# A change to a kernel

A Trainium2 kernel in raw Bass. Each change is traced through the code before it is run; then its result is given, and at the end why.

## The inputs

From the reference program:

~~~python
D_MODEL = 1024
BATCH = 1
SEQ = 512
DEPTH = 2
GRID_W = 64
CTX_LEN = 256
D_MIX = D_MODEL
BRANCH_W = D_MIX // 2
A_HEADS = 8
A_QK = BRANCH_W // (2 * A_HEADS)
A_V = 2 * A_QK
CONV_W = 3
C_HEADS = 8
C_HEAD_DIM = BRANCH_W // C_HEADS
NA_KH = 8
NA_KW = 16
D_GROUPS = 8
D_GROUP_W = BRANCH_W // D_GROUPS
Q_BLOCK = 128
ROPE_BASE = 10000.0
EPS = 1e-6
N_EVEN = (DEPTH + 1) // 2
N_ODD = DEPTH // 2
EVEN_IN = 8 * BRANCH_W
ODD_IN = 6 * BRANCH_W
N_MIXERS = 2
N_ATTN_LAYERS = (DEPTH + 1) // 2
N_SGU_LAYERS = DEPTH // 2
N_HEADS = 16
N_KV_HEADS = 4
HEAD_DIM = 64
Q_PER_KV = N_HEADS // N_KV_HEADS
WINDOW = 128
BLOCK = 128
Q_DIM = N_HEADS * HEAD_DIM
KV_DIM = N_KV_HEADS * HEAD_DIM
QKV_DIM = Q_DIM + 2 * KV_DIM
ALIBI_MAX_BIAS = 8.0
CHUNK = 128
SGU_HALF = 3 * D_MODEL
N_SGU_GROUPS = 8
SGU_GROUP_DIM = SGU_HALF // N_SGU_GROUPS
D_FF = 2816
CONV_WIDTH = 3
_drawn_inputs = setup_inputs
def setup_inputs(seed=0):
    out = dict(first_inputs(seed))
    for name, value in second_inputs(seed + 1).items():
        if name != "x":
            out[name + "_2"] = value
    return out
def setup_inputs(seed=0):
    import zlib
    import numpy as np
    out = dict(_drawn_inputs(seed))
    spreads = {}
    factors = {'lam_a': 8.0,
     'rpb_c': 6.061,
     'sgu_ln_g_2': 4.099,
     'sgu_ln_b_2': 8.0,
     'sgu_b_s_2': 2.931,
     'ffn_conv_b_2': 3.935}
    for name, (base, spread) in spreads.items():
        noise = np.random.default_rng([zlib.crc32(name.encode()), seed]).standard_normal(out[name].shape)
        drawn = base * np.exp(spread * noise) if base else spread * noise
        out[name] = __import__('jax').numpy.asarray(drawn.astype(out[name].dtype))
    for name, factor in factors.items():
        out[name] = (out[name] * factor).astype(out[name].dtype)
    return out
~~~

## The kernel

This version passes the check below. Parts that the changes do not touch are left out, as marked.

~~~python
import math
from contextlib import ExitStack
import numpy as np
import concourse.bass as bass
from concourse import mybir
from concourse.alu_op_type import AluOpType as ALU
ACT = mybir.ActivationFunctionType
AX = mybir.AxisListType.X
F32 = mybir.dt.float32
F32R = mybir.dt.float32r
ds = bass.ds
P = 128
D = 1024
KT = D // P
TX, TC = 512, 256
TA = TX + TC
WORK = 32768
RING = 3
A_HEADS, A_QK = 8, 32
# ... lines 20 to 26 left out
EPS = 1e-6
# ... lines 28 to 30 left out
def _params():
    at = 0
# ... lines 33 to 47 left out
FIRST, WIDTH_OF = {}, []
# ... lines 49 to 52 left out
def build_kernel(nc, dram, out):
    with ExitStack() as ctx:
# ... lines 55 to 61 left out
        whi = sb("whi", [P, RING, 2048])
        ring_at = (nc.sbuf_base + 31) // 32 * 32
        raw = sb("raw", [P, RING, 2048])
        wlo = nc.alloc_sbuf_tensor_at("wlo", [P, RING, 2048], F32, offset=ring_at)
        mats = sb("mats", [P, 4, P])
        ident, ones, blk, rot = (mats[:, i, :] for i in range(4))
        wave = sb("wave", [P, 2, 512])
# ... lines 69 to 73 left out
        root = sb("root", [P, 6])
# ... lines 75 to 77 left out
        eps = sb("eps", [P, 1])
        bq8 = sb("bq8", [P, 8])
        lam4 = sb("lam4", [P, 4])
# ... lines 81 to 84 left out
        hroot = nc.alloc_sbuf_tensor_at("hroot", [P, 4, 6, 2], F32, offset=temp_at + 4 * 1600)
# ... lines 86 to 91 left out
        stat = sb("stat", [P, 96])
        ps = ctx.enter_context(nc.psum_tensor("ps", [P, 8, 512], F32))
        def place(name, at, shape, dtype=F32):
            return nc.alloc_sbuf_tensor_at(name, [P, *shape], dtype, offset=work_at + 4 * at)
        def parts(name, at, shape):
            return place(name, at, shape, F32R)
        def par(name, i, n=1):
            return pc[:, ds(PARAMS[name][0] + i, n)]
        h1hi, h1lo = parts("h1hi", 0, [KT, TA]), parts("h1lo", 6144, [KT, TA])
        cx = place("ctx", 12288, [KT, TC])
        A0 = 14336
# ... lines 103 to 108 stand in the diff
        sgb = place("sgb", A0 + 17000, [TA])
        y1, y1c = place("y1", A0, [KT, TX]), place("y1c", A0 + 16384, [KT, TC])
        mod_w = [place("mod_w0", 0, [6, 2048]), place("mod_w1", A0, [6, 2048])]
# ... lines 112 to 118 stand in the diff
        oq, ok = place("oq", A0, [4, TX]), place("ok", A0 + 2048, [4, TA])
        ov = place("ov", A0 + 5120, [6, 512])
        ogn, ogd, oud, oot = (place(k, A0 + 8192 + i * 2048, [4, TX]) for i, k in enumerate(("ogn", "ogd", "oud", "oot")))
        o1hi, o1lo = parts("o1hi", 0, [KT, TX]), parts("o1lo", 4096, [KT, TX])
        dft = place("dft", 0, [2, 4, TX])
        four = place("four", 4096, [4, 1024])
        bias_t = [place(f"bias_t{i}", 10240 + i * 960, [15, 64]) for i in range(2)]
        h2hi, h2lo = parts("h2hi", 0, [KT, TX]), parts("h2lo", 4096, [KT, TX])
        y2, ywo = place("y2", 0, [KT, TX]), place("ywo", 8192, [KT, TX])
# ... lines 128 to 136 left out
        ESTK, OSTK, SSTK = ([(FIRST[k] + 1 + i) % RING for i in range(2)] for k in ("out0", "out1", "wo"))
        sq = [temp[:, i * TA:(i + 1) * TA] for i in range(2)]
        acc = temp[:, 2 * TA:3 * TA]
# ... lines 140 to 142 left out
        rx, rc, sums = ps[:, 7, :], ps[:, 6, TC:2 * TC], ps[:, 6, 48:54]
# ... lines 144 to 147 left out
        panel_done = sem("panel_done")
        params_in, consts_in, x_in, out_done = sem("params_in"), sem("consts_in"), sem("x_in"), sem("out_done")
# ... lines 150 to 155 left out
        NORM = {k: i for i, k in enumerate(NORMS)}
# ... lines 157 to 170 left out
        n_hi = {k: sem(f"{k}_hi") for k in NORMS if "pre" in k}
        n_ok = {k: sem(f"{k}_done") for k in NORMS}
        e_free, zed, cb_in, sg_in, b_free = (sem(n) for n in ("e_free", "z_made", "cb_copied",
                                                              "gate_b_made", "b_made"))
        rot_mm, rot_done = sem("rotated"), sem("rope_done")
# ... lines 176 to 183 stand in the diff
        o_free = sem("odd_free")
        fo = {k: sem(f"fourier_{k}") for k in ("const", "half", "copied", "full", "out")}
        y_free = {k: sem(f"{k}_free") for k in ("out0", "out1", "wo", "ffn0_out", "sgu_out", "ffn1_out")}
        v_free, kdup = sem("v_copied"), sem("k_doubled")
        alibi_ready, dist_in = sem("alibi_ready"), sem("dist_in")
        swa_even = sem("swa_even_heads")
        sa = {k: sem(f"swa_{k}") for k in ("scores", "negmax", "exp", "probs", "transposed",
                                           "copied", "pv", "out", "hi", "lo", "mixed")}
        ff = [{k: sem(f"ffn{i}_{k}") for k in ("scaled", "tap", "taps", "gelu", "gated")} for i in range(2)]
# ... lines 193 to 201 stand in the diff
            sp.dma_start(x[:], dram["xT"]).then_inc(x_in, 16)
            sp.dma_start(cx[:], dram["ctxT"]).then_inc(x_in, 16)
            sp.dma_start(mats[:], dram["mats"]).then_inc(params_in, 16)
            def load(phase, k, n):
                if n >= RING:
                    sp.wait_ge(panel_done, n - RING + 1)
                sp.dma_start(raw[:, n % RING, 0:WIDTH_OF[n]], dram[phase][k, :, :])\
# ... lines 209 to 218 left out
            sp.dma_start(wave[:], dram["wave"]).then_inc(consts_in, 16)
            sp.dma_start(small[:], dram["dft64"]).then_inc(consts_in, 16)
            sp.dma_start(mask64[:], dram["mask64"]).then_inc(consts_in, 16)
            for e in range(2, 16):
                load("even", e, e)
                if e in MOD1_AFTER:
                    m = MOD1_AFTER.index(e)
                    if m:
                        sp.wait_ge(mod_used, 12 + m)
                    sp.dma_start(mraw[:], dram["mod1"][m, :, :]).then_inc(mod1_in, 16)
            sp.wait_ge(mod_used, 24)
            sp.dma_start(wst[:], dram["wsT"]).then_inc(late_in, 16)
            sp.dma_start(bsb[:], dram["bs"]).then_inc(late_in, 16)
            for phase, count, width in PHASES[1:]:
                p0 = FIRST[phase]
# ... lines 234 to 240 stand in the diff
                        sp.wait_ge(sa["scores"], 16)
                    load(phase, k, n)
            for kt in range(KT):
                sp.wait_ge(n_ok["ffnpost1"], kt + 1)
                sp.dma_start(out[:, kt, :], x[:, kt, :]).then_inc(out_done, 16)
            sp.wait_ge(out_done, 16 * KT)
        @block.tensor
        def _(pe):
            def r(ap):
                return ap.bitcast(F32R)
# ... lines 251 to 262 left out
            def feature_panel(n, banks, cbank, hi, lo, kts=range(KT)):
# ... lines 264 to 269 left out
                last.then_inc(panel_done, 1)
            def paced_panel(n, banks, cbank, hi, lo, parts_made, kts=range(KT)):
# ... lines 272 to 281 left out
                last.then_inc(panel_done, 1)
            def paced_pair(n, hi, lo, parts_made):
                pe.wait_ge(split_done, n + 2)
                for kt in range(KT):
                    pe.wait_ge(parts_made, kt + 1)
                    for i in range(2):
                        for j in range(2):
                            last = x_part(n + i, 2 * i + j, j, kt, hi, lo, kt == 0, kt == KT - 1)
                        if kt == KT - 1:
                            last.then_inc(panel_done, 1)
# ... lines 292 to 327 left out
            def mod_columns(layer, k):
                pe.wait_ge(mod_rows, 12 * layer + k + 1)
                for j in range(2):
                    at = 64 * layer + 4 * k + 2 * j
# ... lines 332 to 346 left out
            def sums_added(key):
# ... lines 348 to 350 left out
                column_sums(sq[1], range(4), False, True).then_inc(n_mm, 1)
            def spread(key, tiles):
# ... lines 353 to 357 left out
            def ctx_sums(i):
# ... lines 359 to 361 left out
                column_sums(sq[1], range(4, 6), False, True).then_inc(c_mm, 1)
# ... lines 363 to 368 left out
            def transposed(o, in_):
                return pe.transpose(o, in_, ident)
# ... lines 371 to 381 left out
            def even_panel(e):
                s = e % 2
                if e in (4, 6, 8):
                    pe.wait_ge(e_free, e)
                elif e >= 10:
                    pe.wait_ge((zed, b_free)[s], (e - 8) // 2)
                elif e in (2, 3):
                    pe.wait_ge(e_free, e - 1)
                if e in (4, 5):
                    token_panel(e, 3 * s, 6, h1hi, h1lo)
                elif e == 0:
                    paced_panel(e, (0, 1), 4, h1hi, h1lo, n_ok["pre0"])
                else:
                    feature_panel(e, (2 * s, 2 * s + 1), 4 + s, h1hi, h1lo)
            even_panel(0)
            even_panel(1)
            pe.wait_ge(mod_ready, 2)
            for k in range(8, 12):
# ... lines 400 to 411 stand in the diff
            def stacked_product(o, slot, q_at, width, k_at, n):
# ... lines 413 to 470 stand in the diff
                    last = pe.matmul(ps[:, 4, 16 * t + 2 * c:16 * t + 2 * c + 2], sq[t % 2][:, c * P:(c + 1) * P],
                                     blk[:, 0:P:64], start=True, stop=True)
                last.then_inc(ea["sums"], 1)
            for t in range(4):
                pe.wait_ge(ea["inverse"], t + 1)
                if t >= 2:
                    pe.wait_ge(ea["normed"], t - 1)
# ... lines 478 to 482 left out
                last.then_inc(ea["spread"], 1)
# ... lines 484 to 519 left out
            last.then_inc(panel_done, 1)
# ... lines 521 to 618 left out
            def swa_scores(u):
# ... lines 620 to 622 left out
                k0 = 0 if n else P
# ... lines 624 to 727 left out
        def _(act):
            order = [0, 0]
            def step(ins):
                order[1] += 1
                ins.then_inc(act_order, 1)
                act.wait_ge(act_order, order[0] + order[1])
            def tell(ins, done, value):
                ins.then_inc(done, 1)
                act.wait_ge(done, value)
            def copy(o, in_, func=ACT.Identity, **kw):
                return act.activation(o, in_, func, **kw)
# ... lines 739 to 753 left out
            def norm_root(key, tiles=range(4)):
                act.wait_ge(n_mm, 2 * NORM[key] + 1)
                tell(copy(root[:, tiles[0]:tiles[-1] + 1], sums[:, tiles[0]:tiles[-1] + 1], ACT.Sqrt, bias=eps[:, 0:1],
                          scale=1.0 / D), n_rt, 2 * NORM[key] + 1)
# ... lines 758 to 760 left out
            def hi_parts(key, hi, layer, ctx_too):
                for kt in range(KT):
                    full = sq[kt % 2]
# ... lines 764 to 767 left out
            def scaled_parts(key, after, gain):
                for kt in range(KT):
                    act.wait_ge(n_ok[after], kt + 1)
                    copy(h2hi[:, kt, :], x[:, kt, :], scale=gain(kt)).then_inc(n_hi[key], 1)
# ... lines 772 to 776 left out
            def mod_row(layer, k):
# ... lines 778 to 781 left out
                copy(rows[k % 2], mod_bank(layer, k)).then_inc(mod_rows, 1)
# ... lines 783 to 797 left out
            def features_out(n, s, o, co, func=ACT.Identity, scale=1.0):
                act.wait_ge(panel_done, n + 1)
                step(copy(co, ps[:, 4 + s, :].rearrange("p (j n) -> p j n", j=2), func, scale=scale))
                return copy(o, ps[:, 2 * s:2 * s + 2, :], func, scale=scale)
            for e in range(8):
                s = e % 2
                if e // 2 == 2:
                    act.wait_ge(panel_done, e + 1)
# ... lines 806 to 818 left out
            for j in range(4):
                e = 8 + 2 * j
                act.wait_ge(panel_done, e + 1)
                step(copy(eob[:, j, TX:TA], ps[:, 4, 0:TC]))
                tell(copy(eob[:, j, 0:TX], ps[:, 0, :]), cb_in, j + 1)
                mod_row(1, MOD1_AFTER.index(e))
                act.wait_ge(panel_done, e + 2)
                if j:
                    act.wait_ge(b_free, j)
                step(copy(sgb[:, TX:TA], ps[:, 5, TC:2 * TC], ACT.Silu))
                tell(copy(sgb[:, 0:TX], ps[:, 3, :], ACT.Silu), sg_in, j + 1)
# ... lines 830 to 899 stand in the diff
                    n, s = FIRST[phase] + k, k % 2
                    act.wait_ge(panel_done, n + 1)
                    for j in range(2):
                        kw = dict(bias=par(bias, 2 * k + j)) if bias else {}
                        square(norm, 2 * k + j, ps[:, 2 * s + j, :], **kw)
                    if bias:
                        step(copy(dst[:, 2 * k, 0:TX], ps[:, 2 * s, :], bias=par(bias, 2 * k)))
                        last = copy(dst[:, 2 * k + 1, 0:TX], ps[:, 2 * s + 1, :], bias=par(bias, 2 * k + 1))
# ... lines 908 to 911 left out
            for k in range(4):
                n, s = FIRST["out0"] + k, k % 2
                if k < 3:
                    act.wait_ge(panel_done, n + 1)
# ... lines 916 to 919 left out
                if k == 3:
                    copy(y1[:, 6:8, 0:TX], ps[:, 2:4, :]).then_inc(y_free["out0"], 1)
                    norm_root("post0")
                    act.wait_ge(panel_done, n + 1)
# ... lines 924 to 934 left out
            def odd_out(k):
                b, s = k // 2, k % 2
                act.wait_ge(panel_done, FIRST["odd"] + k + 1)
                if b == 3:
                    at = (2, 5)[s]
                    last = copy(ov[:, :, s * 256:(s + 1) * 256].rearrange("p (b t) n -> p b t n", t=2),
                                ps[:, at:at + 3, :].rearrange("p b (t n) -> p b t n", t=2))
                else:
                    at = ((0, 2), (4, 0), (2, 0), None, (0, 2), (4, 0))[b][s]
# ... lines 944 to 988 left out
            def odd_exp(u):
# ... lines 990 to 992 left out
                scr = ps[:, 2 * (u % 2):2 * (u % 2) + 2, :].rearrange("p b n -> p (b n)")
                act.activation(oprob[u % 4][:, :], scr[:, 0:TA], ACT.Exp, bias=stat[:, 8 + u % 4:9 + u % 4],
                               accum_out=stat[:, 16 + u % 4:17 + u % 4]).then_inc(oa["exp"], 1)
# ... lines 996 to 1022 left out
            for k in range(5):
                act.wait_ge(q_scaled, k + 1)
                dst = sq8[:, 2 * k:2 * k + 2, :] if k < 4 else sk2[:]
                for j in range(2):
                    ins = copy(dst[:, j, :], dst[:, j, :],
                               bias=bq8[:, 2 * k + j:2 * k + j + 1] if k < 4 else par("b_qkv", 8 + j),
                               scale=0.125 if k < 4 else 1.0)
# ... lines 1030 to 1034 left out
            def swa_exp(u):
                k0 = 0 if u % 4 else P
# ... lines 1037 to 1040 left out
                for q in range(4):
                    act.activation(
                        sprob[u % 4][:, q, k0:256],
                        ps[:, 2 * (u % 2) + q // 2, q % 2 * 256 + k0:q % 2 * 256 + 256], ACT.Exp,
                        bias=stat[:, 32 + o + q:33 + o + q], accum_out=stat[:, 48 + o + q:49 + o + q])\
                        .then_inc(sa["exp"], 1)
                copy(stat[:, 64 + o:68 + o], stat[:, 64 + o:68 + o], ACT.Exp).then_inc(sa["exp"], 1)
            def swa_copy(u):
# ... lines 1049 to 1051 left out
                k0 = 0 if u % 4 else 1
# ... lines 1053 to 1140 left out
        def _(dve):
            order = [0, 0]
            def step(ins):
                order[1] += 1
                ins.then_inc(dve_order, 1)
                dve.wait_ge(dve_order, order[0] + order[1])
            def tell(ins, done, value):
                ins.then_inc(done, 1)
                dve.wait_ge(done, value)
            def split_at(n):
                if n < N_PANELS:
                    slot, width = n % RING, WIDTH_OF[n]
# ... lines 1153 to 1175 left out
            def pre_norm(key, ctx_too, hi, lo, mul, shift):
                dve.wait_ge(n_mm, 2 * NORM[key] + 2)
                per = 2 if ctx_too else 1
                def low(kt):
                    full = sq[kt % 2]
# ... lines 1181 to 1187 left out
                for kt in range(KT):
                    full = sq[kt % 2]
# ... lines 1190 to 1216 left out
            def normed(key, y, kt, mul):
# ... lines 1218 to 1220 left out
            def post_norm(key, y, copied, mul):
                norm_inverse(key)
                dve.wait_ge(y_free[copied], KT if y is y2 else 4)
# ... lines 1224 to 1226 left out
            def post_then_scaled(post, y, copied, mul, pre, gain):
# ... lines 1228 to 1233 left out
                dve.wait_ge(y_free[copied], KT if y is y2 else 4)
# ... lines 1235 to 1251 left out
            def modulation(layer, a, b, count):
                cols = ps[:, 6, 64 * layer:64 * layer + 48].rearrange("p (k c) -> p k c", c=2)
# ... lines 1254 to 1265 left out
            input_scale(0)
            pre_norm("pre0", True, h1hi, h1lo, lambda kt, c: amul[:, kt, c:c + 1],
                     lambda kt, c: modc[0][:, kt, c:c + 1])
            for n in range(2, 4):
                split_at(n)
# ... lines 1271 to 1284 stand in the diff
                step(dve.tensor_scalar(ycv[:, 0:769], zpad[:, 1:770], cw[1], None, ALU.mult))
                for a in (0, 2):
                    step(dve.scalar_tensor_tensor(out=ycv[:, 0:769], in0=zpad[:, a:a + 769], scalar=cw[a],
                                                  in1=ycv[:, 0:769], op0=ALU.mult, op1=ALU.add))
                dve.wait_ge(sg_in, j + 1)
                step(dve.tensor_tensor(sgb[:, TX:TA], sgb[:, TX:TA], ps[:, 5, 0:TC], ALU.mult))
# ... lines 1291 to 1350 stand in the diff
                dve.tensor_copy(hwide[:, t, :, :].rearrange("p c (a n) -> p c a n", a=2),
                                hroot[:, t, :, :].unsqueeze(3).broadcast_to([P, 6, 2, 64])).then_inc(ea["inverse"], 1)
            for t in range(2, 4):
                split_tensor(h1hi, h1lo, np.s_[:, 4 + t, :], eob[:, t, :], ea["mixed"], t + 1)
            for t in range(4):
                dve.wait_ge(ea["spread"], t + 1)
# ... lines 1357 to 1360 left out
                split_tensor(h1hi, h1lo, np.s_[:, t, :], ega[:, t, :], ea["mixed"], t + 5)
# ... lines 1362 to 1396 left out
            dve.wait_ge(panel_done, FIRST["odd"] + 12)
            step(dve.memset(sq[0], 0.0))
            for s in range(2):
                other = 64 - 64 * s
                dve.tensor_copy(wlo[other:other + 64, OSTK[s], TA:2 * TA].bitcast(F32R), sq[0][other:other + 64, :])\
                    .then_inc(oa["zeroed"], 1)
            for f in range(4):
                dve.wait_ge(fo["full"], f + 1)
                tell(dve.tensor_tensor(ogd[:, f, :], ogd[:, f, :], ps[:, 4 + f, :], ALU.mult), fo["out"], f + 1)
            def odd_max(u):
# ... lines 1407 to 1413 left out
                scr = ps[:, b:b + 2, :].rearrange("p b n -> p (b n)")
# ... lines 1415 to 1429 left out
                split_tensor(o1hi, o1lo, np.s_[:, 4 + t, :], ogd[:, t, :], oa["mixed"], t + 1)
            for t in range(4):
                step(dve.tensor_tensor(oot[:, t, :], oot[:, t, :], ogn[:, t, :], ALU.mult))
                split_tensor(o1hi, o1lo, np.s_[:, t, :], oot[:, t, :], oa["mixed"], t + 5)
# ... lines 1434 to 1461 left out
            def swa_max(u):
                g, n = u // 4, u % 4
                k0 = 0 if n else P
                o = 4 * (u % 4)
                dve.wait_ge(sa["scores"], u + 1)
                scr = ps[:, 2 * (u % 2):2 * (u % 2) + 2, :].rearrange("p b (q n) -> p (b q) n", q=2)[:, :, k0:256]
# ... lines 1468 to 1477 left out
                    split_tensor(h2hi, h2lo, np.s_[:, t, :], so[:, t, :], sa["mixed"], t + 1)
            swa_max(0)
            swa_max(1)
            for u in range(16):
                if u + 2 < 16:
                    swa_max(u + 2)
                k0 = 0 if u % 4 else P
# ... lines 1485 to 1554 left out
            dve.wait_ge(sg["root"], 1)
# ... lines 1556 to 1563 left out
            def mix(k):
                s = k % 2
                for j in range(2):
# ... lines 1567 to 1574 left out
                    mixed = ps[:, 4 + 2 * s + j, :].rearrange("p (c n) -> p c n", c=4)
# ... lines 1576 to 1580 left out
            for k in range(12):
                split_at(p0 + k + 2)
                dve.wait_ge(panel_done, p0 + k + 1)
# ... lines 1584 to 1594 left out
        def _(pool):
            pool.wait_ge(late_in, 32)
            pool.affine_select(out=wst[:], in_=wst[:], compare_op=ALU.is_ge, fill=0.0, base=0,
                               pattern=[[0, SG_GROUPS], [1, P]], channel_multiplier=-1).then_inc(sg["ws"], 1)
            def lo_part(done, count, hi, full, out):
# ... lines 1600 to 1614 stand in the diff
                v = bias_t[h % 2][:]
                pool.tensor_tensor(v, v, mask64[:].unsqueeze(1).broadcast_to([P, 15, 64]), ALU.add)\
                    .then_inc(oa["bias"], 1)
                pool.wait_ge(oa["bias"], h + 1)
                a, s, t = h % 2 * 64, h % 2, h // 2
                pool.wait_ge(oa["hi"], 3 * (h + 1))
                lo_part(oa["lo"], 2 * h + 1, whi[a:a + 64, OSTK[s], 0:TX], oq[a:a + 64, t, :],
                        whi[64 - a:128 - a, OSTK[s], 0:TX])
                lo_part(oa["lo"], 2 * h + 2, wlo[a:a + 64, OSTK[s], 0:TA], ok[a:a + 64, t, :],
# ... lines 1624 to 1630 left out
            for g in range(KV_HEADS):
                s = g % 2
                pool.wait_ge(sa["hi"], 3 * (g + 1))
                for half in range(2):
                    r0, r1, cols = 64 * half, 64 - 64 * half, slice(half * 1024, half * 1024 + 1024)
# ... lines 1636 to 1638 left out
def _constants():
# ... lines 1640 to 1643 left out
    rot = np.zeros((P, P), f)
# ... lines 1645 to 1653 left out
    wave = np.stack([np.cos(ang.astype(np.float64)), np.sin(ang.astype(np.float64))], 1).astype(f)
# ... lines 1655 to 1662 left out
    scale = 1 / math.sqrt(TX * 64)
# ... lines 1664 to 1678 left out
def _panels(w, cols=256):
# ... lines 1680 to 1690 left out
def kernel(**inputs):
# ... lines 1692 to 1716 left out
    part = [w[:, i * 512:(i + 1) * 512] for i in range(8)]
# ... lines 1718 to 1739 left out
~~~

## The check

Each version is built for the chip and then run in the instruction-level simulator with its race detector on. The run must end, and the outputs must be finite and agree with the reference within bounds. A version can fail by a data race, a semaphore race, a deadlock, NaN or inf, wrong values, a read of memory that it has not written, or a refusal by the build. The simulator fills memory that was never written with NaN and refuses most reads of bytes that still belong to an earlier tile. The race detector takes semaphore waits and drains, with what follows from them, as order. Queue order serves between TensorE's matmuls and transposes, except in the row-tile case below; on another engine it does not order a compute instruction's write after an earlier compute instruction's read, whatever the distance. It also counts as data races, when nothing orders them, two engines on one PSUM bank and 32-partition quadrant, reads included; two matmuls from different row tiles of one tiling mode into one bank and quadrant; and two Pool instructions in which different Q7 cores both read or both write the same 16 partitions, the cores being counted from each operand's start partition. A wait on an engine's compute instruction covers its earlier compute instructions. Most reads of SBUF or PSUM bytes last written under another tensor's name are refused, padding included.

## Change 1, to the kernel above

~~~diff
--- before.py
+++ after.py
@@ -103,6 +103,7 @@
         eq, ek = place("eq", A0, [4, TA]), place("ek", A0 + 3072, [4, TA])
         ev = place("ev", A0 + 6144, [6, 512])
         hwide = place("hwide", A0, [4, 6, P])
+        eql, ekl = parts("eql", A0, [4, TA]), parts("ekl", A0 + 3072, [4, TA])
         ega, eob, eot = (place(k, A0 + 9216 + i * 3072, [4, TA]) for i, k in enumerate(("ega", "eob", "eot")))
         zpad = place("zpad", A0 + 15360, [776])
         ycv = place("ycv", A0 + 16200, [776])
@@ -112,7 +113,7 @@
         rows_t = place("rows", A0 + 17800, [512])
         rows = [rows_t[0:2, i * 256:(i + 1) * 256] for i in range(2)]
         atx = [place(f"atx{i}", i * 3072, [6, 512]) for i in range(2)]
-        atc = [place(f"atc{i}", 6144 + i * 512, [2, 256]) for i in range(2)]
+        ept = [place(f"ept{i}", i * 768, [6, P]) for i in range(4)]
         prob = [place(f"prob{i}", 7168 + i * 1536, [2, TA]) for i in range(3)]
         prob.append(temp[:, 0:2 * TA].rearrange("p (m n) -> p m n", m=2))
         oprob = [place(f"oprob{i}", 7168 + i * 768, [TA]) for i in range(4)]
@@ -176,8 +177,8 @@
         mod_in, mod1_in, mod_used, late_in = ([sem(f"mod_in{i}") for i in range(6)], sem("mod1_in"),
                                                 sem("mod_used"), sem("late_in"))
         ea = {k: sem(f"even_{k}") for k in ("scores", "negmax", "exp", "probs", "transposed",
-                                            "copied", "pv", "out", "zeroed", "hi", "lo", "sq", "sums", "root", "inverse", "spread",
-                                            "normed", "mixed", "lam", "lam_exp")}
+                                            "copied", "pv", "out", "hi", "lo", "sq", "sums", "var", "root",
+                                            "inverse", "spread", "normed", "mixed", "lam", "lam_exp")}
         oa = {k: sem(f"odd_{k}") for k in ("scores", "negmax", "exp", "probs", "transposed",
                                            "copied", "pv", "out", "zeroed", "hi", "lo", "bias_in", "bias", "mixed",
                                            "biased")}
@@ -193,9 +194,14 @@
         q_scaled, u_scaled = sem("qk_scaled"), sem("sgu_u_scaled")
         sg = {k: sem(f"sgu_{k}") for k in ("v", "moments", "root", "normed", "gelu", "gated",
                                            "rowsum", "ws", "rows_copied", "uhalf")}
+        EVEN_UNITS = [(hp, t, a) for hp in range(4) for t in range(6) for a in range(2)]
+        EVEN_MOVES = [2 if t < 4 else 1 for _, t, _ in EVEN_UNITS]
+        moved = [sum(EVEN_MOVES[:u]) for u in range(len(EVEN_UNITS) + 1)]
+        ROPE = [(side, j) for j in range(4) for side in range(2)]
         block = ctx.enter_context(nc.Block())
         def mod_bank(layer, k):
-            return ps[0:2, 5 if layer == 0 and k < 8 else 7, 0:256]
+            at = 256 * layer
+            return ps[0:2, 6 if layer else 5 if k < 8 else 7, at:at + 256]
         @block.sync
         def _(sp):
             sp.dma_start(pc[:], dram["params"]).then_inc(params_in, 16)
@@ -234,7 +240,7 @@
                 for k in range(count):
                     n = p0 + k
                     if (phase, k) == ("out0", 1):
-                        sp.wait_ge(ea["scores"], 96)
+                        sp.wait_ge(ea["scores"], 48)
                     elif (phase, k) == ("out1", 1):
                         sp.wait_ge(oa["scores"], 32)
                     elif (phase, k) == ("wo", 1):
@@ -400,12 +406,18 @@
                 mod_panel(0, k)
                 mod_columns(0, k)
             for e in range(2, 16):
+                if 4 <= e < 12:
+                    side, j = ROPE[e - 4]
+                    pe.wait_ge(e_free, 2 * side + j // 2 + 1)
+                    if e > 4:
+                        pe.wait_ge(rot_done, e - 4)
+                    pe.matmul(ps[:, 7, :], rot, (eq, ek)[side][:, j, 0:TX], start=True, stop=True).then_inc(rot_mm, 1)
                 even_panel(e)
                 if e in MOD1_AFTER:
                     m = MOD1_AFTER.index(e)
-                    if m == 1:
+                    if m == 0:
                         pe.wait_ge(mod_ready, 4)
-                    if m:
+                    else:
                         mod_columns(1, m - 1)
                     mod_panel(1, m)
             mod_columns(1, 11)
@@ -413,58 +425,68 @@
                 q = r(whi[:, slot, q_at:q_at + P])
                 pe.matmul(o, q, r(wlo[:, slot, k_at:k_at + n]), start=True, stop=False)
                 return pe.matmul(o, q, r(wlo[:, slot, width + k_at:width + k_at + n]), start=False, stop=True)
+            def even_scores(u):
+                hp, t, a = EVEN_UNITS[u]
+                b, slot, at = 3 * (u % 2), ESTK[hp // 2], hp % 2 * TA
+                if t == 0 and a == 0:
+                    pe.wait_ge(ea["lo"], 2 * (hp + 1))
+                if u >= 2:
+                    pe.wait_ge(ea["exp"], 2 * (u - 1))
+                def term(o, m, i, k0, n):
+                    rows = slice(64 * a + 32 * m, 64 * a + 32 * m + 32)
+                    q = (whi[rows, slot, at + t * P:at + t * P + P], eql[rows, hp, t * P:(t + 1) * P])[i == 2]
+                    k = (wlo[rows, slot, at + k0:at + k0 + n], ekl[rows, hp, k0:k0 + n])[i == 1]
+                    return pe.matmul(o, r(q), r(k), start=i == 0, stop=i == 2)
+                if t < 4:
+                    for i in range(3):
+                        term(ps[:, b + 1, 0:256], 0, i, 512, 256)
+                    for i in range(3):
+                        term(ps[:, b, :], 0, i, 0, 512)
+                        term(ps[:, b + 2, :], 1, i, 256, 512)
+                    for i in range(3):
+                        last = term(ps[:, b + 1, 256:512], 1, i, 0, 256)
+                else:
+                    for i in range(3):
+                        for m in range(2):
+                            last = term(ps[:, b + m, 0:256], m, i, 512, 256)
+                last.then_inc(ea["scores"], 1)
+            def even_pv(p, half):
+                hp, t, _ = EVEN_UNITS[2 * p]
+                kts = (range(3 * half, 3 * half + 3), range(4 + half, 5 + half))[t >= 4]
+                if half == 0:
+                    pe.wait_ge(ea["copied"], moved[2 * p + 2])
+                    if t == 4:
+                        pe.wait_ge(ea["out"], 2 * hp + 1)
+                    elif t == 0 and hp:
+                        pe.wait_ge(ea["out"], 2 * hp)
+                for kt in kts:
+                    for a in range(2):
+                        h = 2 * hp + a
+                        last = pe.matmul(ps[64 * a:64 * a + 64, 7, t % 4 * P:t % 4 * P + P], ev[:, kt, h * 64:h * 64 + 64],
+                                         ept[(2 * p + a) % 4][:, kt, :], start=kt == (0 if t < 4 else 4), stop=kt == 5)
+                if half:
+                    last.then_inc(ea["pv"], 1)
+            def even_transposes(u, kts, n):
+                if n:
+                    pe.wait_ge(ea["copied"], n)
+                for i, kt in enumerate(kts):
+                    at = kt * P if EVEN_UNITS[u][1] < 4 else (kt - 4) * P
+                    last = transposed(ps[:, 6, i * P:(i + 1) * P], prob[u % 4][:, 0, at:at + P])
+                last.then_inc(ea["transposed"], 1)
             pe.wait_ge(b_free, 4)
-            for t in range(8):
-                if t >= 2:
-                    pe.wait_ge(rot_done, t - 1)
-                src = (eq, ek)[t // 4]
-                pe.matmul(ps[:, t % 2, :], rot, src[:, t % 4, 0:TX], start=True, stop=True).then_inc(rot_mm, 1)
-            pe.wait_ge(rot_done, 8)
-            units = [(h, t) for h in range(A_HEADS) for t in range(6)]
-            def even_scores(v):
-                h, t = units[v // 2]
-                m, b = v % 2, 2 * (v % 2)
-                if v % 12 == 0:
-                    pe.wait_ge(ea["lo"], 3 * (h + 1))
-                if v >= 2:
-                    pe.wait_ge(ea["exp"], v - 1)
+            even_scores(0)
+            even_scores(1)
+            for u, (hp, t, a) in enumerate(EVEN_UNITS):
+                if u + 2 < len(EVEN_UNITS):
+                    even_scores(u + 2)
+                pe.wait_ge(ea["probs"], u + 1)
                 if t < 4:
-                    stacked_product(ps[:, b, :], ESTK[h % 2], m * TA + t * P, TA, 0, TX)
-                    last = stacked_product(ps[:, b + 1, 0:TC], ESTK[h % 2], m * TA + t * P, TA, TX, TC)
-                else:
-                    last = stacked_product(ps[:, b, 0:TC], ESTK[h % 2], m * TA + t * P, TA, TX, TC)
-                last.then_inc(ea["scores"], 1)
-            def even_pv(h, part):
-                if part == 0:
-                    pe.wait_ge(ea["copied"], 6 * h + 6)
-                    if h >= 1:
-                        pe.wait_ge(ea["out"], h)
-                if part < 3:
-                    for kt in range(2 * part, 2 * part + 2):
-                        pe.matmul(ps[0:64, 6, :], ev[:, kt, h * 64:h * 64 + 64], atx[h % 2][:, kt, :],
-                                  start=kt == 0, stop=kt == 5)
-                    return
-                for kt in range(2):
-                    last = pe.matmul(ps[0:64, 7, 0:TC], ev[:, 4 + kt, h * 64:h * 64 + 64], atc[h % 2][:, kt, :],
-                                     start=kt == 0, stop=kt == 1)
-                last.then_inc(ea["pv"], 1)
-            for v in range(6):
-                even_scores(v)
-            for u, (h, t) in enumerate(units):
-                if u + 3 < len(units):
-                    even_scores(2 * u + 6)
-                    even_scores(2 * u + 7)
-                pe.wait_ge(ea["probs"], u + 1)
-                if u >= 1:
-                    pe.wait_ge(ea["copied"], u)
-                for kt in range(6 if t < 4 else 2):
-                    last = transposed(ps[:, 4 + kt // 4, kt % 4 * P:kt % 4 * P + P],
-                                      prob[u % 4][:, 0, kt * P:(kt + 1) * P])
-                last.then_inc(ea["transposed"], 1)
-                if 1 <= t <= 4 and h:
-                    even_pv(h - 1, t - 1)
-            for part in range(4):
-                even_pv(A_HEADS - 1, part)
+                    even_transposes(u, range(4), moved[u])
+                if u >= 2:
+                    even_pv(u // 2 - 1, u % 2)
+                even_transposes(u, range(4, 6), moved[u] + (t < 4))
+            even_pv(len(EVEN_UNITS) // 2 - 1, 0)
+            even_pv(len(EVEN_UNITS) // 2 - 1, 1)
             for t in range(4):
                 pe.wait_ge(ea["sq"], t + 1)
                 for c in range(6):
@@ -830,70 +852,55 @@
                 mod_row(1, MOD1_AFTER.index(e + 1))
             act.wait_ge(ea["lam"], 1)
             tell(copy(lam4[:, 0:2], lam4[:, 0:2], ACT.Exp), ea["lam_exp"], 1)
-            units = [(h, t) for h in range(A_HEADS) for t in range(6)]
-            def even_exp(v):
-                u, m = v // 2, v % 2
-                n = TA if units[u][1] < 4 else TC
-                act.wait_ge(ea["negmax"], v + 1)
+            def even_hi(hp):
+                slot, at = ESTK[hp // 2], hp % 2 * TA
+                copy(whi[:, slot, at:at + TA].bitcast(F32R), eq[:, hp, :]).then_inc(ea["hi"], 1)
+                copy(wlo[:, slot, at:at + TA].bitcast(F32R), ek[:, hp, :]).then_inc(ea["hi"], 1)
+            def even_exp(u):
+                t, b = EVEN_UNITS[u][1], 3 * (u % 2)
+                act.wait_ge(ea["negmax"], u + 1)
                 if u >= 4:
-                    act.wait_ge(ea["transposed"], u - 3)
-                scr = ps[:, 2 * m:2 * m + 2, :].rearrange("p b n -> p (b n)")
-                act.activation(prob[u % 4][:, m, 0:n], scr[:, 0:n], ACT.Exp, bias=stat[:, v % 8:v % 8 + 1],
-                               accum_out=stat[:, 8 + v % 8:9 + v % 8]).then_inc(ea["exp"], 1)
+                    act.wait_ge(ea["transposed"], moved[u - 3])
+                flat = ps[:, b:b + 3, :].rearrange("p b n -> p (b n)")
+                for m in range(2):
+                    n = TA if t < 4 else TC
+                    at = m * (TA if t < 4 else 512)
+                    act.activation(prob[u % 4][:, m, 0:n], flat[:, at:at + n], ACT.Exp,
+                                   bias=stat[:, 2 * (u % 4) + m:2 * (u % 4) + m + 1],
+                                   accum_out=stat[:, 8 + u % 4:9 + u % 4] if m else stat[:, 32 + u:33 + u])\
+                        .then_inc(ea["exp"], 1)
             def even_copy(u):
-                h, t = units[u]
-                act.wait_ge(ea["transposed"], u + 1)
-                if h >= 2:
-                    act.wait_ge(ea["pv"], h - 1)
-                flat = ps[:, 4:6, :].rearrange("p b (k n) -> p (b k) n", n=P)
-                if t < 4:
-                    copy(atx[h % 2][:, :, t * P:(t + 1) * P], flat[:, 0:6, :]).then_inc(ea["copied"], 1)
-                else:
-                    copy(atc[h % 2][:, :, (t - 4) * P:(t - 3) * P], flat[:, 0:2, :]).then_inc(ea["copied"], 1)
-            def even_out(h):
-                act.wait_ge(ea["pv"], h + 1)
-                o = eot[h % 2 * 64:h % 2 * 64 + 64, h // 2, :]
-                step(copy(o[:, 0:TX], ps[0:64, 6, :]))
-                tell(copy(o[:, TX:TA], ps[0:64, 7, 0:TC]), ea["out"], h + 1)
-            def even_hi(h, part):
-                a, s, t = h % 2 * 64, h % 2, h // 2
-                if h >= 2:
-                    act.wait_ge(ea["scores"], 12 * (h - 1))
-                for m in range(2):
-                    if part == 0:
-                        r0 = a + 32 * m
-                        copy(whi[r0:r0 + 32, ESTK[s], m * TA:(m + 1) * TA].bitcast(F32R), eq[r0:r0 + 32, t, :])\
-                            .then_inc(ea["hi"], 1)
-                    else:
-                        r0 = 64 * m
-                        copy(wlo[r0:r0 + 64, ESTK[s], 0:TA].bitcast(F32R), ek[a:a + 64, t, :]).then_inc(ea["hi"], 1)
-            act.wait_ge(ea["zeroed"], 4)
+                if u >= 4:
+                    act.wait_ge(ea["pv"], u // 2 - 1)
+                for i, kts in enumerate(((0, 4), (4, 6))[2 - EVEN_MOVES[u]:]):
+                    act.wait_ge(ea["transposed"], moved[u] + i + 1)
+                    copy(ept[u % 4][:, kts[0]:kts[1], :], ps[:, 6, 0:(kts[1] - kts[0]) * P]
+                         .rearrange("p (k n) -> p k n", n=P)).then_inc(ea["copied"], 1)
+            def even_out(hp, part):
+                act.wait_ge(ea["pv"], 6 * hp + (4, 6)[part])
+                cols = (slice(0, TX), slice(TX, TA))[part]
+                tell(copy(eot[:, hp, cols], ps[:, 7, 0:(TX, TC)[part]]), ea["out"], 2 * hp + part + 1)
+            act.wait_ge(panel_done, 16)
             act.wait_ge(rot_done, 8)
-            for h in range(2):
-                even_hi(h, 0)
-                even_hi(h, 1)
-            for v in range(4):
-                even_exp(v)
-            for u, (h, t) in enumerate(units):
-                if u + 2 < len(units):
-                    even_exp(2 * u + 4)
-                    even_exp(2 * u + 5)
-                if u:
-                    even_copy(u - 1)
-                if t >= 4 and h + 2 < A_HEADS:
-                    even_hi(h + 2, t - 4)
-                if t == 5 and h:
-                    even_out(h - 1)
-            even_copy(len(units) - 1)
-            even_out(A_HEADS - 1)
+            even_hi(0)
+            even_exp(0)
+            for u, (hp, t, a) in enumerate(EVEN_UNITS):
+                if u + 1 < len(EVEN_UNITS):
+                    even_exp(u + 1)
+                even_copy(u)
+                if (t, a) == (1, 0) and hp < 3:
+                    even_hi(hp + 1)
+                if (t, a) == (0, 1) and hp:
+                    even_out(hp - 1, 1)
+                elif (t, a) == (4, 1):
+                    even_out(hp, 0)
+            even_out(3, 1)
             for t in range(4):
                 if t >= 2:
                     act.wait_ge(ea["sums"], t - 1)
                 copy(sq[t % 2], eot[:, t, :], ACT.Square).then_inc(ea["sq"], 1)
-            act.wait_ge(ea["sums"], 4)
-            tell(copy(hroot[:].rearrange("p t c a -> p t (c a)"),
-                      ps[:, 4, 0:64].rearrange("p (t n) -> p t n", n=16)[:, :, 0:12],
-                      ACT.Sqrt, bias=eps[:, 0:1], scale=1.0 / 64), ea["root"], 1)
+            act.wait_ge(ea["var"], 1)
+            tell(copy(hroot[:], hroot[:], ACT.Sqrt, scale=1.0 / 64), ea["root"], 1)
             def out_copy(phase, norm, dst, bias=None):
                 act.preload_act_table(ACT.Sqrt)
                 for k in range(4):
@@ -1271,14 +1278,28 @@
             dve.wait_ge(mod_cols, 12)
             modulation(0, 16, 24, 3)
             output_scale(0)
+            dve.wait_ge(consts_in, 48)
+            def rope(n):
+                side, j = ROPE[n]
+                src, tmp = (eq, ek)[side][:, j, 0:TX], acc[:, 0:TX]
+                dve.wait_ge(rot_mm, n + 1)
+                step(dve.tensor_tensor(tmp, ps[:, 7, :], wave[:, 1, :], ALU.mult))
+                step(dve.tensor_tensor(src, src, wave[:, 0, :], ALU.mult))
+                tell(dve.tensor_tensor(src, src, tmp, ALU.add), rot_done, n + 1)
             for n in range(4, 9):
+                if n >= 6:
+                    rope(n - 6)
                 split_at(n)
             step(dve.memset(zpad[:, 0:771], 0.0))
             for j in range(4):
+                if j < 3:
+                    rope(3 + 2 * j)
                 split_at(9 + 2 * j)
                 dve.wait_ge(cb_in, j + 1)
                 step(dve.tensor_tensor(zpad[:, 514:770], eob[:, j, TX:TA], ps[:, 4, TC:2 * TC], ALU.mult))
                 tell(dve.tensor_tensor(zpad[:, 1:513], eob[:, j, 0:TX], ps[:, 1, :], ALU.mult), zed, j + 1)
+                if j < 2:
+                    rope(4 + 2 * j)
                 if j < 3:
                     split_at(10 + 2 * j)
                 cw = [par("conv_b", 4 * tap_i + j) for tap_i in range(3)]
@@ -1291,60 +1312,59 @@
                 step(dve.tensor_tensor(sgb[:, 0:TX], sgb[:, 0:TX], ps[:, 2, :], ALU.mult))
                 step(dve.tensor_tensor(eob[:, j, TX:TA], sgb[:, TX:TA], ycv[:, 513:769], ALU.mult))
                 tell(dve.tensor_tensor(eob[:, j, 0:TX], sgb[:, 0:TX], ycv[:, 0:512], ALU.mult), b_free, j + 1)
+            def even_lo(hp):
+                slot, at = ESTK[hp // 2], hp % 2 * TA
+                for i, (lo, full, hi) in enumerate(((eql, eq, whi), (ekl, ek, wlo))):
+                    dve.wait_ge(ea["hi"], 2 * hp + i + 1)
+                    dve.tensor_tensor(lo[:, hp, :], full[:, hp, :], hi[:, slot, at:at + TA], ALU.subtract)\
+                        .then_inc(ea["lo"], 1)
+            even_lo(0)
             dve.wait_ge(mod_cols, 24)
             modulation(1, 0, 24, 5)
-            dve.wait_ge(panel_done, 16)
-            step(dve.memset(sq[0], 0.0))
-            for s in range(2):
-                dve.tensor_copy(whi[:, ESTK[s], 0:2 * TA].bitcast(F32R).rearrange("p (m n) -> p m n", m=2),
-                                sq[0].unsqueeze(1).broadcast_to([P, 2, TA])).then_inc(ea["zeroed"], 1)
-                other = 64 - 64 * s
-                dve.tensor_copy(wlo[other:other + 64, ESTK[s], TA:2 * TA].bitcast(F32R), sq[0][other:other + 64, :])\
-                    .then_inc(ea["zeroed"], 1)
-            dve.wait_ge(consts_in, 48)
-            for t in range(8):
-                src = (eq, ek)[t // 4][:, t % 4, 0:TX]
-                dve.wait_ge(rot_mm, t + 1)
-                tmp = sgb[:, 0:TX]
-                step(dve.tensor_tensor(tmp, ps[:, t % 2, :], wave[:, 1, :], ALU.mult))
-                step(dve.tensor_tensor(src, src, wave[:, 0, :], ALU.mult))
-                tell(dve.tensor_tensor(src, src, tmp, ALU.add), rot_done, t + 1)
             lamp = par("lam", 0, 128).rearrange("p (a b n) -> p a b n", a=2, b=2)
             step(dve.tensor_tensor(lam_t[:].rearrange("p (a n) -> p a n", a=2), lamp[:, :, 0, :], lamp[:, :, 1, :], ALU.mult))
             tell(dve.tensor_reduce(lam4[:, 0:2], lam_t[:].rearrange("p (a n) -> p a n", a=2), AX, ALU.add), ea["lam"], 1)
             dve.wait_ge(ea["lam_exp"], 1)
             step(dve.tensor_tensor(lam4[:, 2:3], lam4[:, 1:2], lam4[:, 0:1], ALU.subtract))
             step(dve.tensor_scalar(lam4[:, 3:4], lam4[:, 2:3], -LAM0, None, ALU.add))
-            units = [(h, t) for h in range(A_HEADS) for t in range(6)]
-            def even_max(v):
-                n = TA if units[v // 2][1] < 4 else TC
-                dve.wait_ge(ea["scores"], v + 1)
-                scr = ps[:, 2 * (v % 2):2 * (v % 2) + 2, :].rearrange("p b n -> p (b n)")
-                dve.tensor_reduce(stat[:, v % 8:v % 8 + 1], scr[:, 0:n], AX, ALU.max, negate=True)\
-                    .then_inc(ea["negmax"], 1)
-            for v in range(4):
-                even_max(v)
-            for u, (h, t) in enumerate(units):
-                if u + 2 < len(units):
-                    even_max(2 * u + 4)
-                    even_max(2 * u + 5)
+            def even_max(u):
+                b, o = 3 * (u % 2), 2 * (u % 4)
+                dve.wait_ge(ea["scores"], u + 1)
+                if EVEN_UNITS[u][1] < 4:
+                    scr = ps[:, b:b + 3, :].rearrange("p b n -> p (b n)").rearrange("p (m n) -> p m n", m=2)
+                else:
+                    scr = ps[:, b:b + 2, 0:TC]
+                dve.tensor_reduce(stat[:, o:o + 2], scr, AX, ALU.max, negate=True).then_inc(ea["negmax"], 1)
+            even_max(0)
+            even_max(1)
+            for u, (hp, t, a) in enumerate(EVEN_UNITS):
                 n = TA if t < 4 else TC
-                o = 2 * (u % 4)
+                i = u % 4
                 dve.wait_ge(ea["exp"], 2 * u + 2)
-                step(dve.reciprocal(stat[:, 16 + o:18 + o], stat[:, 8 + o:10 + o]))
-                step(dve.tensor_tensor(stat[:, 17 + o:18 + o], stat[:, 17 + o:18 + o], lam4[:, 3:4], ALU.mult))
-                p = prob[u % 4]
-                step(dve.tensor_scalar(p[:, 0, 0:n], p[:, 0, 0:n], stat[:, 16 + o:17 + o], None, ALU.mult))
-                tell(dve.scalar_tensor_tensor(out=p[:, 0, 0:n], in0=p[:, 1, 0:n], scalar=stat[:, 17 + o:18 + o],
-                                              in1=p[:, 0, 0:n], op0=ALU.mult, op1=ALU.add), ea["probs"], u + 1)
-                if (h, t) == (7, 1):
+                step(dve.reciprocal(stat[:, 12 + i:13 + i], stat[:, 8 + i:9 + i]))
+                step(dve.scalar_tensor_tensor(out=stat[:, 16 + i:17 + i], in0=stat[:, 32 + u:33 + u], scalar=lam4[:, 3:4],
+                                              in1=stat[:, 12 + i:13 + i], op0=ALU.mult, op1=ALU.mult))
+                p = prob[i]
+                dve.scalar_tensor_tensor(out=p[:, 0, 0:n], in0=p[:, 1, 0:n], scalar=stat[:, 16 + i:17 + i],
+                                         in1=p[:, 0, 0:n], op0=ALU.mult, op1=ALU.add).then_inc(ea["probs"], 1)
+                if u + 2 < len(EVEN_UNITS):
+                    even_max(u + 2)
+                if (t, a) == (2, 0) and hp < 3:
+                    even_lo(hp + 1)
+                if u == 40:
                     split_at(FIRST["out0"])
+            step(dve.scalar_tensor_tensor(out=stat[:, 32:80], in0=stat[:, 32:80], scalar=64 * EPS, in1=stat[:, 32:80],
+                                          op0=ALU.mult, op1=ALU.mult))
             dve.wait_ge(ea["out"], 8)
             for t in range(4):
                 step(dve.scalar_tensor_tensor(out=ega[:, t, :], in0=eot[:, t, :], scalar=subl[:, 0:1], in1=ega[:, t, :],
                                               op0=ALU.mult, op1=ALU.mult))
             for t in range(2):
                 split_tensor(h1hi, h1lo, np.s_[:, 4 + t, :], eob[:, t, :], ea["mixed"], t + 1)
+            dve.wait_ge(ea["sums"], 4)
+            tell(dve.tensor_tensor(hroot[:].rearrange("p t c a -> p t (c a)"),
+                                   ps[:, 4, 0:64].rearrange("p (t n) -> p t n", n=16)[:, :, 0:12],
+                                   stat[:, 32:80].rearrange("p (t n) -> p t n", n=12), ALU.add), ea["var"], 1)
             dve.wait_ge(ea["root"], 1)
             step(dve.reciprocal(hroot[:], hroot[:]))
             for t in range(4):
@@ -1600,15 +1620,6 @@
                 pool.tensor_tensor(out.bitcast(F32R), full, hi, ALU.subtract).then_inc(done, 1)
                 pool.wait_ge(done, count)
             pool.wait_ge(sg["ws"], 1)
-            for h in range(A_HEADS):
-                a, s, t = h % 2 * 64, h % 2, h // 2
-                pool.wait_ge(ea["hi"], 4 * (h + 1))
-                for m in range(2):
-                    r0, r1 = a + 32 * m, 64 - a + 32 * m
-                    lo_part(ea["lo"], 3 * h + m + 1, whi[r0:r0 + 32, ESTK[s], m * TA:(m + 1) * TA], eq[r0:r0 + 32, t, :],
-                            whi[r1:r1 + 32, ESTK[s], m * TA:(m + 1) * TA])
-                lo_part(ea["lo"], 3 * h + 3, wlo[a:a + 64, ESTK[s], 0:TA], ek[a:a + 64, t, :],
-                        wlo[a:a + 64, ESTK[s], TA:2 * TA])
             pool.wait_ge(consts_in, 48)
             for h in range(8):
                 pool.wait_ge(oa["bias_in"], 16 * (h + 1))
~~~

### Trace

1. Hunks in order.
 - Buffers: `eql`/`ekl` are F32R views over `eq`/`ek`. `ept0..3` at work 0..3072 replace `atc`.
 - Semaphores: `ea["zeroed"]` goes, `ea["var"]` comes. Tables `EVEN_UNITS` (48), `EVEN_MOVES`, `moved`, `ROPE` are new. `mod_bank` for layer 1 moves to bank 6, columns 256:512.
 - Sync: the out0 panel 1 load waits for scores 48 instead of 96.
 - PE: rope matmuls into bank 7 during e = 4..11; scores as K=32 products in banks 0..5; transposes in bank 6; PV in bank 7.
 - ACT: `even_hi`, `even_exp`, `even_copy`, `even_out` rewritten; the square root now waits for `var`.
 - DVE: ropes interleaved with splits; `even_lo(0)` after the j loop; new max, probability and variance code.
 - Pool: the lo-part loop is removed, which held the waits on `ea["hi"]` and the increments of `ea["lo"]`.

2. Views. `eql` has the base and size of `eq` ([4, TA] at A0), and `ekl` matches `ek`. `even_lo` writes `lo[:, hp, :]` from `full[:, hp, :]` in place, elementwise. The ACT readers of `eq` have finished by then through the `hi` wait. PE reads `eql` only after `pe.wait_ge(ea["lo"], 2 * (hp + 1))`. The names match the writer: closed.

3. `ept`: four tiles of 6*128 = 768 words end at 3072. `even_copy(4)` writes `ept[0]`, read by PV of pair 0; its wait is `ea["pv"]` >= 4//2-1 = 1. `even_copy(47)` waits for 22, and the last reader of `ept[3]` is pair 21, count 22: closed.

4. `mod_bank(1, m)` shares bank 6 with the column results. `mod_panel(1,0)` now follows `pe.wait_ge(mod_ready, 4)`, and the later ones follow `mod_columns(1, m - 1)`, whose first line waits for `mod_rows` 12+m, so ACT has read the earlier row. The lines of `modulation` where `mod_ready` would rise are left out. Nothing printed contradicts it.

5. Could the interleaved ropes lock up? e=4: rope matmul 0 needs e_free 1. e=5 waits for rot_done 1, which is DVE `rope(0)` before `split_at(6)`; splits 4 and 5 come earlier. e=8 waits for rot_done 4, `rope(3)` at j=0, whose matmul was issued at e=7. e=9 waits for rot_done 5: `rope(4)` follows zed 1, which needs cb_in 1, that is panel_done 9, panel 8. That panel precedes e=9. e=11 waits for rot_done 7: `rope(6)` follows zed 2, after panel 10. `rope(7)` at j=2 uses the matmul of e=11. All eight in order 0,1,2,3,4,5,6,7: no cycle. Bank 7 is free of layer 1 modulation by the new `mod_bank`.

6. The sync load: 48 units increment `scores` once each, and panel 17 uses slot 2 = ESTK[0]. Wait 48 covers every read of the slots: closed.

7. The start of attention, ACT side. After the j loop ACT runs, in program order:
 `act.wait_ge(ea["lam"], 1)`
 `tell(copy(lam4[:, 0:2], lam4[:, 0:2], ACT.Exp), ea["lam_exp"], 1)`
 `act.wait_ge(panel_done, 16)`
 `act.wait_ge(rot_done, 8)`
 `even_hi(0)`, which gives `ea["hi"]` = 1, 2.
 So `hi` can rise only after `lam` is 1.

8. DVE side. After b_free 4 it runs `even_lo(0)`, whose first line for i=0 is `dve.wait_ge(ea["hi"], 2 * hp + i + 1)`, value 1. Only after it come `dve.wait_ge(mod_cols, 24)`, `modulation(1, 0, 24, 5)`, and then `tell(dve.tensor_reduce(lam4[:, 0:2], ...), ea["lam"], 1)`. So `lam` can rise only after `hi` is 1.

9. Does anything else supply either semaphore? The printed increments of `ea["hi"]` are in `even_hi`, and its first call is below the `lam` wait. `ea["lam"]` is incremented only by the DVE tell. The `mod_row` loop of ACT comes before and holds no `hi`. The version before change 1 had the subtraction on Pool, so DVE reached the `lam` reduction without any `hi`; moving it to DVE above that reduction closes the ring. Each engine's wait blocks its own stream, since the Trainium skill's architecture page gives every engine its own instruction stream synchronised only through semaphores. ACT waits for `lam` on DVE, and DVE waits for `hi` on ACT: a cycle on every schedule. The left-out lines between the two blocks are not seen, but the printed blocks of both engines are contiguous around these waits.

10. Who else stops: PE finishes panels and `mod_columns(1, 11)`, passes b_free 4, and stops in `even_scores(0)` at `ea["lo"]` >= 2. Sync waits later for scores 48. No engine can break the ring.

11. Scores, further on. For t<4, m=0 writes `ps[:, b + 1, 0:256]` from rows 64a..64a+31, and m=1 writes `ps[:, b + 1, 256:512]` from rows 64a+32..64a+63. They are different row tiles into one bank with only queue order and six other products between them. The Trainium skill's PSUM page says different row tiles may not use one bank at once. This would be a data race candidate, but it lies behind the `lo` wait of step 10 and is not reached.

12. Numerics. Probabilities are p0 + p1*(s0*lam/s1), that is the old value times s0. The variance adds 64*EPS*s0² and the root scales by 1/64, so the norm cancels s0. `stat[32+u]` with u = 12hp+2t+a matches `(t n)` with n=12. Stat columns end at 79 < 96. DVE reuse of `stat[16+i]` follows later `step` waits. Transposes: `moved` gives 2 per unit for t<4, and `even_exp(u)` waits for `moved[u - 3]`, which covers unit u-4: closed.

13. Ranking. The ACT/DVE ring of steps 7 to 9 is certain and met before the first score matmul. The shared bank b+1 of step 11 comes after it and is never executed. The forecast is a deadlock: DVE in `even_lo(0)` for `hi` 1, ACT for `lam` 1.

Verdict before the run: it deadlocks (chance of passing: 2 in 100).

### Result

The version deadlocked.

~~~text
DeadlockException: Deadlock detected!
simulate(): machine quiescent with 48 timeline(s) still parked — deadlock:
  core 0 I-12978: parked on SemWait { wait: SyncWait { sync_type: semaphore, id: 184, ant_name: Some("even_lam"), wait_mode: sem_ge_imm, wait_value: Some(1), wait_reg: None }, receive_overhead_ns: 8 }
  core 0 I-15214: parked on SemWait { wait: SyncWait { sync_type: semaphore, id: 174, ant_name: Some("even_hi"), wait_mode: sem_ge_imm, wait_value: Some(1), wait_reg: None }, receive_overhead_ns: 7 }
  core 0 I-18817: parked on SemWait { wait: SyncWait { sync_type: semaphore, id: 197, ant_name: Some("odd_bias_in"), wait_mode: sem_ge_imm, wait_value: Some(16), wait_reg: None }, receive_overhead_ns: 35 }
  core 0 I-198: parked on SemWait { wait: SyncWait { sync_type: semaphore, id: 166, ant_name: Some("even_scores"), wait_mode: sem_ge_imm, wait_value: Some(48), wait_reg: None }, receive_overhead_ns: 0 }
[cut]
~~~

## Trying a fix

Steps 7 to 9 name this ring: `even_lam` 1 (I-12978) is ACT's wait, `even_hi` 1 (I-15214) DVE's; the message is cut. `even_lo(0)` must follow the `lam` tell. Step 11's shared bank, reached next, needs a wait; `rot_mm`, finished at 8, can carry it.

~~~diff
--- before.py
+++ after.py
@@ -440,8 +440,10 @@
                 if t < 4:
                     for i in range(3):
-                        term(ps[:, b + 1, 0:256], 0, i, 512, 256)
+                        last = term(ps[:, b + 1, 0:256], 0, i, 512, 256)
+                    last.then_inc(rot_mm, 1)
                     for i in range(3):
                         term(ps[:, b, :], 0, i, 0, 512)
                         term(ps[:, b + 2, :], 1, i, 256, 512)
+                    pe.wait_ge(rot_mm, 9 + 8 * hp + 2 * t + a)
                     for i in range(3):
                         last = term(ps[:, b + 1, 256:512], 1, i, 0, 256)
@@ -1319,5 +1321,4 @@
                     dve.tensor_tensor(lo[:, hp, :], full[:, hp, :], hi[:, slot, at:at + TA], ALU.subtract)\
                         .then_inc(ea["lo"], 1)
-            even_lo(0)
             dve.wait_ge(mod_cols, 24)
             modulation(1, 0, 24, 5)
@@ -1336,4 +1337,5 @@
                     scr = ps[:, b:b + 2, 0:TC]
                 dve.tensor_reduce(stat[:, o:o + 2], scr, AX, ALU.max, negate=True).then_inc(ea["negmax"], 1)
+            even_lo(0)
             even_max(0)
             even_max(1)
~~~

DVE now raises `lam` before it waits for `hi`, so ACT reaches `even_hi(0)` and the ring is open. The `rot_mm` wait orders the two row tiles in bank b+1; its counts run 9 to 40, after every rope wait, since `lo` follows `rot_done` 8. A left-out use of `rot_mm` is unlikely. The attention code has never run, so a further hidden race or wrong value is the main risk. Chance of passing: 80 in 100.

The patched version passed the check.

The pass confirms that opening the ring ends the deadlock; the patched version was not run on a chip. It is a cure. `even_lo(0)` now comes after `modulation(1, 0, 24, 5)` in DVE's stream, so the first scores wait for that too. "`even_lo(0)` must follow the `lam` tell" is too strong: ACT could instead run `even_hi(0)`, with its two waits, above its `lam` wait. The `rot_mm` order was not tested alone, and the try rests on left-out lines for other uses of `rot_mm`; the pass shows no harm from one.

## Why change 1 failed

A wait can end only if its increment does not itself lie behind that wait. This follows from the code and the Trainium skill's architecture page: engines run their own streams and synchronise only through semaphores. Before the change, Pool took the wait for `hi`, leaving DVE free to signal `lam`. A chip would be harmed too (not run): the skill's page on debugging hangs names unsatisfiable semaphore waits as a cause.

The trace in hindsight. The forecast before the run was right, and steps 7 to 9 decided it.

Step 10 is incomplete: it omits Pool's parked wait on `odd_bias_in`. Step 4 rested on left-out lines for `mod_ready`.

Step 11's candidate is in the failing version, but no run reached it without a wait: the deadlock came first, and the patched version puts a `rot_mm` wait between the m = 0 and m = 1 groups of bank b+1. By the check's rule queue order does not serve between different row tiles of one tiling mode in one bank and quadrant, so the six products between the groups are no order. The deadlock settled neither this nor steps 3 and 12; the pass agrees with steps 3 and 12.

To carry over. When work that waits on another engine moves to a new engine, or to a new place in a stream, list what the engine that runs it still has to signal below the wait, and check that the awaited engine does not need one of those signals first, directly or through other engines.
